# A change to a kernel

A Trainium2 kernel in raw Bass. Each change is traced through the code before it is run; then its result is given, and at the end why.

## The inputs

From the reference program:

~~~python
D_MODEL = 1024
BATCH = 1
SEQ = 1024
DEPTH = 1
ATT_HEADS = 8
ATT_HEAD_DIM = 64
ATT_WIDTH = ATT_HEADS * ATT_HEAD_DIM
Q_BLOCK = 128
FORGET_BIAS_CENTER = 2.0
GM_GROUPS = 4
GM_GROUP_DIM = 128
GM_WIDTH = GM_GROUPS * GM_GROUP_DIM
GM_CHUNK = 128
PEER_HEADS = 8
PEER_KEY_DIM = 256
PEER_HALF = PEER_KEY_DIM // 2
N_KEYS = 128
N_EXPERTS = N_KEYS * N_KEYS
PEER_TOPK = 16
PEER_TOK_BLOCK = 128
IN_COLS = 3 * ATT_WIDTH + ATT_HEADS + 2 * GM_WIDTH + 2 * D_MODEL
SPLIT_POINTS = (ATT_WIDTH, 2 * ATT_WIDTH, 3 * ATT_WIDTH, 3 * ATT_WIDTH + ATT_HEADS,
                3 * ATT_WIDTH + ATT_HEADS + 2 * GM_WIDTH,
                3 * ATT_WIDTH + ATT_HEADS + 2 * GM_WIDTH + D_MODEL)
EPS = 1e-6
kernel_name = "fox_gmlp_peer_adaln_hybrid"
_drawn_inputs = setup_inputs
def setup_inputs(seed: int = 0) -> dict:
    key = jax.random.key(seed)
    ks = jax.random.split(key, 20)
    nrm = jax.random.normal
    L, D = DEPTH, D_MODEL
    return {
        "x": nrm(ks[0], (BATCH, SEQ, D), jnp.float32),
        "c": nrm(ks[1], (BATCH, D), jnp.float32),
        "w_mod": nrm(ks[2], (L, D, 6 * D), jnp.float32) * (0.5 * D ** -0.5),
        "b_mod": nrm(ks[3], (L, 6 * D), jnp.float32) * 0.02,
        "norm1_g": 1.0 + 0.05 * nrm(ks[4], (L, D), jnp.float32),
        "w_in": nrm(ks[5], (L, D, IN_COLS), jnp.float32) * D ** -0.5,
        "b_forget": FORGET_BIAS_CENTER + 0.5 * nrm(ks[6], (L, ATT_HEADS), jnp.float32),
        "ln_v_g": 1.0 + 0.05 * nrm(ks[7], (L, GM_WIDTH), jnp.float32),
        "w_spatial": nrm(ks[8], (L, GM_GROUPS, GM_CHUNK, GM_CHUNK), jnp.float32) * GM_CHUNK ** -0.5,
        "b_spatial": 1.0 + 0.1 * nrm(ks[9], (L, GM_GROUPS, GM_CHUNK), jnp.float32),
        "w_branch_a": nrm(ks[10], (L, ATT_WIDTH, D), jnp.float32) * ATT_WIDTH ** -0.5,
        "w_branch_b": nrm(ks[11], (L, GM_WIDTH, D), jnp.float32) * GM_WIDTH ** -0.5,
        "w_out": nrm(ks[12], (L, D, D), jnp.float32) * D ** -0.5,
        "norm2_g": 1.0 + 0.05 * nrm(ks[13], (L, D), jnp.float32),
        "w_query": nrm(ks[14], (L, D, PEER_HEADS * PEER_KEY_DIM), jnp.float32) * D ** -0.5,
        "sub_keys": nrm(ks[15], (L, PEER_HEADS, 2, N_KEYS, PEER_HALF), jnp.float32) * PEER_HALF ** -0.5,
        "expert_u": nrm(ks[16], (L, N_EXPERTS, D), jnp.float32) * D ** -0.5,
        "expert_v": nrm(ks[17], (L, N_EXPERTS, D), jnp.float32) * PEER_HEADS ** -0.5,
        "final_g": 1.0 + 0.05 * nrm(ks[18], (D,), jnp.float32),
    }
def setup_inputs(seed=0):
    import zlib
    import numpy as np
    out = dict(_drawn_inputs(seed))
    spreads = {}
    factors = {'b_mod': 3.358,
     'norm1_g': 4.522,
     'b_forget': 2.716,
     'ln_v_g': 8.0,
     'b_spatial': 4.318,
     'norm2_g': 14.066}
    for name, (base, spread) in spreads.items():
        noise = np.random.default_rng([zlib.crc32(name.encode()), seed]).standard_normal(out[name].shape)
        drawn = base * np.exp(spread * noise) if base else spread * noise
        out[name] = __import__('jax').numpy.asarray(drawn.astype(out[name].dtype))
    for name, factor in factors.items():
        out[name] = (out[name] * factor).astype(out[name].dtype)
    return out
~~~

## The kernel

This version passes the check below. Parts that the changes do not touch are left out, as marked.

~~~python
from contextlib import ExitStack
import concourse.bass as bass
from concourse import mybir
F32 = mybir.dt.float32
F32R = mybir.dt.float32r
BF16 = mybir.dt.bfloat16
F16 = mybir.dt.float16
U32 = mybir.dt.uint32
ALU = mybir.AluOpType
ACT = mybir.ActivationFunctionType
AX = mybir.AxisListType
P = 128
D = 1024
SEQ = 1024
KD = D // P
TT = SEQ // P
HALF = 512
NH, DH = 8, 64
AW = NH * DH
GG, GD = 4, 128
GW = GG * GD
PH, TOPK, NKEYS = 8, 16, 128
PHALF = 128
NEXP = NKEYS * NKEYS
EPS = 1e-6
# ... lines 26 to 30 left out
GATHERED = 3
DENSE = SEQ - GATHERED * P
HD = DENSE // 2
# ... lines 34 to 41 left out
        self.nc, self.ctx, self.kept = nc, ctx, KEEP
        self.early, self.early_sems = ExitStack(), []
        self.second, self.second_sems = ExitStack(), []
        self.psum = ctx.enter_context(nc.psum_tensor("psum", [P, 8, HALF], F32))
        self.bank = [self.psum[:, n, :] for n in range(8)]
    def sem(self, name, lasting=False):
        stack, sems = {False: (self.early, self.early_sems), RETRIEVE: (self.second, self.second_sems)}.get(lasting, (None, None))
        s = (stack or self.ctx).enter_context(self.nc.semaphore(name))
        if stack:
            sems.append(s)
        return s
# ... lines 53 to 74 left out
    def at(self, name, kb, shape, dt=F32):
        return self.nc.alloc_sbuf_tensor_at(name, shape, dt, offset=BASE + int(kb * KB))
# ... lines 77 to 86 left out
        self.hi = core.at(name + "_hi", kb_hi, shape, F32R)
        self.lo = core.at(name + "_lo", kb_lo, shape, F32R)
# ... lines 89 to 91 left out
    def __init__(self, core, tag, raw, hi, lo, cw=CW, free=4, lasting=False):
# ... lines 93 to 100 left out
    def load(self, sp, s, i, parts, ahead=False):
        if not ahead:
            sp.wait_ge(self.hi_done[s], i + 1)
            sp.wait_ge(self.lo_done[s], i + 1)
        for k, src in parts:
            n = src.shape[0] // P
            sp.dma_start(self.raw[s][:, k:k + n, :], src.rearrange("(k p) n -> p k n", p=P)).then_inc(self.loaded[s], 16)
# ... lines 108 to 121 left out
    def channels_unit(self, nc, pe, bank, s, nb, x, half, unit, kbs=range(KD), xk=0):
# ... lines 123 to 147 left out
        self.xs, self.xn = xs, core.at(f"{tag}_xn", kb_xn, [P, TT, D])
        self.squares = core.at(f"{tag}_squares", kb_squares, [P, D])
        self.tmp = [core.at(f"{tag}_tmp{k}", kb_tmp + 2 * k, [P, HALF]) for k in range(4)]
        self.ss, self.root, self.rstd = (core.at(f"{tag}_s{k}", kb_sums + k / 8, [P, TT]) for k in range(3))
        self.ss_done, self.ms_done, self.root_done, self.xn_done, self.turned, self.affine, self.halved, self.saved = (
            core.sem(f"{tag}_{n}") for n in ("ss_done", "ms_done", "root_done", "xn_done", "turned", "affine", "halved", "saved"))
    def square(self, nc, act, x_in=None):
        for t in range(TT):
            if x_in is not None and t % 4 == 0:
                act.wait_ge(x_in[t // 4], 16)
            if t:
                act.drain()
            nc.scalar.activation(self.squares[:], self.xs[:, t, :], ACT.Square, accum_out=self.ss[:, t:t + 1])
        act.drain().then_inc(self.ss_done, 1)
        act.wait_ge(self.ms_done, 1)
        nc.scalar.activation(self.root[:], self.ss[:], ACT.Sqrt).then_inc(self.root_done, 1)
# ... lines 164 to 175 left out
        self.nc, self.core, self.t = nc, core, t
        self.x, self.w_a, self.w_b, self.w_out, self.x2_dram = x, w_a, w_b, w_out, x2_dram
# ... lines 178 to 183 left out
        self.part = [core.at(f"mg_part{k}", 160 + 2 * k, [P, HALF]) for k in range(4)]
        self.gates = t.gate_dram.rearrange("(a n) t -> n a t", a=2)
        self.xs = [core.at(f"ro_xs{k}", 64 + 4 * k, [P, D]) for k in range(3)]
        self.xn = [core.at(f"ro_xn{k}", 76 + 4 * k, [P, D]) for k in range(2)]
        self.g1, self.scaled, self.squares = (core.at(f"ro_{n}", 84 + 4 * k, [P, D]) for k, n in enumerate(("g1", "scaled", "squares")))
        self.tmp = [core.at(f"ro_tmp{k}", 184 + 4 * k, [P, KD, P]) for k in range(2)]
        self.ss, self.root, self.rstd = (core.at(f"ro_s{k}", 192 + k / 8, [P, TT]) for k in range(3))
# ... lines 191 to 195 left out
        self.out_products, self.tile_read, self.g_in = core.sem("ro_products"), core.sem("ro_tile_read"), core.sem("ro_g_in")
        self.x_in, self.x2_stored = core.sems("ro_x_in", 3), core.sems("ro_x2_stored", 3)
        self.x2_done, self.squared, self.averaged, self.rooted, self.xn_done, self.turned, self.affine, self.halved = (
            core.sem(f"ro_{n}") for n in ("x2_done", "squared", "averaged", "rooted", "xn_done", "turned", "affine", "halved"))
# ... lines 200 to 288 left out
        def square(tile):
            act.wait_ge(self.x2_done, tile + 1)
            nc.scalar.activation(self.squares[:], self.xs[tile % 3][:], ACT.Square, accum_out=self.ss[:, tile:tile + 1])
            act.drain().then_inc(self.squared, 1)
            act.wait_ge(self.averaged, tile + 1)
            nc.scalar.activation(self.root[:, tile:tile + 1], self.ss[:, tile:tile + 1], ACT.Sqrt).then_inc(self.rooted, 1)
# ... lines 295 to 402 left out
def front(nc, core, t, x, c_in, b_mod, norm1_g, norm2_g, ln_v_g, b_forget, norm, ring, ring_g, w_in, w_mod, w_spatial, b_spatial,
# ... lines 404 to 411 left out
    root, rstd = core.at("gm_root", 194.375, [P, TT]), core.at("gm_rstd", 194.5, [P, TT])
# ... lines 413 to 415 left out
    rows = core.at("pr_rows", 100, [P, P])
# ... lines 417 to 422 left out
    PIECES = [(0, HALF), (HALF, D), (D, D + HALF), (D + HALF, 2 * D - CW), (2 * D - CW, 2 * D)]
# ... lines 424 to 427 left out
    x_in, pr_wm_in = core.sems("pr_x_in", 2), core.sems("pr_wm_in", len(PIECES))
    norm_units = [(k, half) for half in range(2) for k in range(KD)]
    staged_r = [core.at(f"pj_staged_r{k}", 160 + 2 * k, [P, HALF], F32R) for k in range(4)]
    stored, qk_hi = core.sems("pj_stored", 4, True), core.sem("pj_qk_hi")
# ... lines 432 to 436 left out
    multiplied, summed, gates_ready, gates_turned, rows_ready = (
        core.sem(f"gm_{n}") for n in ("multiplied", "summed", "gates_ready", "gates_turned", "rows_ready"))
    groups = [("u", COL_U, 2, 4), ("gv", COL_GV, 2, TT), ("f", COL_F, 1, 2), ("v", COL_V, 2, TT), ("qk", 0, 4, 4)]
    slots = [(kind, col + CW * c, c, per) for kind, col, n, per in groups for c in range(n)]
    first = [sum(slot[3] for slot in slots[:n]) for n in range(len(slots) + 1)]
# ... lines 442 to 454 left out
    mx, neg, total, inv = (core.at(f"at_s{n}", 193 + n / 8, [P, 4]) for n in range(4))
    q_in, k_in, decay_in = core.sems("at_q_in", 2), core.sems("at_k_in", 2), core.sems("at_decay_in", 2)
    scored, logits, shifted, exped, prob_turned, copied_a, copied_v, weighed, normed = (
        core.sem(f"at_{n}") for n in ("scored", "logits", "shifted", "exped", "turned", "copied_a", "copied_v",
                                      "weighed", "normed"))
# ... lines 460 to 473 left out
    with nc.Block() as block:
# ... lines 475 to 893 left out
        def _(act):
# ... lines 895 to 966 left out
            def exp(u):
# ... lines 968 to 971 left out
                nc.scalar.activation(prob[u % 4][:, 0:n], prob[u % 4][:, 0:n], ACT.Exp, bias=neg[:, u % 4:u % 4 + 1],
                                     scale=DH ** -0.5, accum_out=total[:, u % 4:u % 4 + 1]).then_inc(exped, 1)
# ... lines 974 to 994 left out
            for n in range(8):
                to = slice((n % 2) * HALF, (n % 2 + 1) * HALF)
# ... lines 997 to 1030 left out
class Ahead:
# ... lines 1032 to 1034 left out
        self.nc, self.core, self.t, self.h = nc, core, t, h
        self.u_rows = expert_u[0].rearrange("(i j) d -> j i d", j=NKEYS)
        self.dram = core.dram("ahead_dram", [self.BLOCKS, P, 2, HD])
        self.un_in, self.stored = core.sems("ah_un_in", 2, True), core.sems("ah_stored", 2, True)
        self.turned, self.hi_out, self.left, self.lo_out, self.hidden, self.gelued = (
            core.sem(f"ah_{n}", True) for n in ("turned", "hi_out", "left", "lo_out", "hidden", "gelued"))
    def place_heads(self):
        at = self.core.at
# ... lines 1043 to 1047 left out
        at = self.core.at
# ... lines 1049 to 1054 left out
    def load(self, sp, n, m):
        sp.wait_ge(self.turned, n * 2 + 2)
        sp.dma_start(self.un[m][:], self.u_rows[:, bass.ds(n * 8 + 7, 1), :].rearrange("j a d -> j (a d)")).then_inc(self.un_in[m], 16)
# ... lines 1058 to 1060 left out
    def turn(self, pe, n, m, pair):
# ... lines 1062 to 1064 left out
        for q in range(2):
            pe.wait_ge(self.lo_out, n * 2 + (q + 1))
            for k in range(4):
                kb = 4 * q + k
# ... lines 1069 to 1076 left out
    def hide(self, pe, n, m, half):
        pe.wait_ge(self.lo_out, n * 2 + 4)
        pe.wait_ge(self.gelued, n * 2 + (half + 1))
        to = slice(half * HD, (half + 1) * HD)
        ops = [(a[:, k, :], b[:, k, to]) for a, b in ((self.ut_lo[m], self.h.hi), (self.ut_hi[m], self.h.lo), (self.ut_hi[m], self.h.hi))
# ... lines 1082 to 1085 left out
    def upper(self, act, n, m):
        for q in range(2):
            act.wait_ge(self.turned, n * 2 + (q + 5))
            act.wait_ge(self.hidden, n * 2 + (4 if n < self.HEADS else 2))
            self.nc.scalar.activation(self.ut(self.ut_hi, m, q), self.turn_bank[q].rearrange("p (k n) -> p k n", k=4),
                                      ACT.Copy).then_inc(self.hi_out, 1)
    def lower(self, act, n, m):
        for q in range(2):
            act.wait_ge(self.left, n * 2 + (q + 1))
            self.nc.scalar.activation(self.ut(self.ut_lo, m, q), self.turn_bank[q].rearrange("p (k n) -> p k n", k=4),
                                      ACT.Copy).then_inc(self.lo_out, 1)
    def gelu(self, act, n, half, first=False):
        act.wait_ge(self.hidden, n * 2 + (half + 5))
        if not first:
            act.wait_ge(self.stored[half], n * 16)
        self.nc.scalar.activation(self.g[half][:], self.hide_bank[half][:, 0:HD], ACT.Gelu_apprx_tanh).then_inc(self.gelued, 1)
# ... lines 1102 to 1107 left out
def retrieve(nc, core, t, ring, sk, sk_in, w_query, h, pick_i, pick_j, gate, ahead, h_rows):
# ... lines 1109 to 1137 left out
    with nc.Block() as block:
# ... lines 1139 to 1201 left out
        def _(pe):
# ... lines 1203 to 1211 left out
            def scores(h, half):
                pe.wait_ge(q_copied, h * U + 2 * half + 2)
                for m in range(2 * half, 2 * half + 2):
                    pe.wait_ge(sc_copied, 4 + h * U + m - 1)
                    for k in range(4):
                        tt, p = 2 * m + k // 2, k % 2
# ... lines 1218 to 1319 left out
        def _(dve):
# ... lines 1321 to 1335 left out
            def search(h, s, parts=1):
                for part in range(parts):
# ... lines 1338 to 1340 left out
                    rows = [(tt, p) for tt in range(TT // parts * part, TT // parts * (part + 1)) for p in range(2)]
# ... lines 1342 to 1401 left out
            def conclude_last(h):
                at = slice(h * TOPK, (h + 1) * TOPK)
                rows = last_hot[:].rearrange("p q k a b -> p (q k) a b")
# ... lines 1405 to 1410 left out
                for p, pick in enumerate((pick_i, pick_j)):
                    first, second = (last_hot[:, p, :, a, :].rearrange("p (t k) b -> p t k b", t=TT) for a in range(2))
# ... lines 1413 to 1434 left out
class Scatter:
    G = 16
    def __init__(self, nc, core, t, ahead):
        self.nc, self.core, self.t, self.ahead = nc, core, t, ahead
# ... lines 1439 to 1452 left out
        self.stored = core.sems("sc_stored", 2)
    GATE_SCALE = 2.0 ** 15
    def prepare(self, pick_i, pick_j, gate, g_row, g_gate):
        nc, core, t = self.nc, self.core, self.t
# ... lines 1457 to 1495 left out
    def vector(self, dve):
        nc = self.nc
        keys = self.iota[:].unsqueeze(1).to_broadcast([P, self.G // 2, NKEYS, 2])
        for g in range(self.GROUPS):
            s = g % 2
            if g >= 2:
                dve.wait_ge(self.placed, g - 1)
            nc.vector.tensor_tensor(self.hot_j[s][:], keys, self.pairs(self.jt, g), ALU.is_equal)
            nc.vector.tensor_tensor(self.hot_i[s][:], keys, self.pairs(self.it, g), ALU.is_equal)
            dve.drain()
            nc.vector.tensor_tensor(self.hot_g[0][s][:], self.hot_j[s][:], self.pairs(self.gp[0], g), ALU.mult)
            nc.vector.tensor_tensor(self.hot_g[1][s][:], self.hot_j[s][:], self.pairs(self.gp[1], g), ALU.mult).then_inc(self.hot_dve, 1)
# ... lines 1508 to 1534 left out
    def scalar(self, act):
# ... lines 1536 to 1538 left out
        for g in range(self.GROUPS):
            tile = g // self.NG
            s = tile % 2
            if g % self.NG == 0 and tile >= 2:
                act.wait_ge(self.stored[s], tile // 2 * 16)
            for q in range(self.G // 4):
                act.wait_ge(self.copied, 4 * g + q + 1)
                b0 = (g % self.NG) * self.G + q * 4
                self.nc.scalar.activation(self.w[s][:, :, b0:b0 + 4], self.core.bank[4 + q].rearrange("p (t j) -> p j t", t=4), ACT.Copy,
                                          scale=1.0 / self.GATE_SCALE).then_inc(self.evicted, 1)
# ... lines 1549 to 1553 left out
    def sync(self, sp, next_u):
# ... lines 1555 to 1557 left out
        for g in range(self.GROUPS):
# ... lines 1559 to 1565 left out
            if g % self.NG == self.NG - 1:
                sp.wait_ge(self.evicted, 4 * (g + 1))
                sp.dma_start(self.t.w_dram[:, :, tile:tile + 1, :].rearrange("c j b n -> j c (b n)"),
                             self.w[tile % 2][:].rearrange("p (c e) t -> p c (e t)", e=2)).then_inc(self.stored[tile % 2], 16)
    def stored_all(self, eng):
        for s in range(2):
            eng.wait_ge(self.stored[s], self.TILES // 2 * 16)
def experts(nc, core, t, expert_u, expert_v, h, h_rows, acc, g_row, g_gate, ahead, scatter, end):
    PRIME = 24
    NSTEP = NKEYS // 2
    NB = DENSE // t.WB
    NKEPT = 4
    KEPT = NKEPT // 2
    NU = DENSE // P - KEPT
    PERIOD = 4
    PER = 4 * PERIOD - 2
    ROWS = 2 * GATHERED
    SLOTS = 2 * ROWS
    un = core.at("ex_un", 188, [P, 2, D])
    vn = core.at("ex_vn", 164, [P, 4, HALF])
    vh = Halves(core, "ex_v", 172, 180, [P, 4, HALF])
# ... lines 1587 to 1593 stand in the diff
    row = [core.at(f"ex_row{s}", 199.5 + s / 16, [P, 2 * ROWS], U32) for s in range(3)]
    dot, act_dot, coef = (core.at(f"ex_{n}", 199.6875 + k / 16, [P, ROWS]) for k, n in enumerate(("dot", "act_dot", "coef")))
    u_rows = expert_u[0].rearrange("(i j) d -> j i d", j=NKEYS)
    v_rows = expert_v[0].rearrange("(i j) d -> j i d", j=NKEYS)
    gates = g_gate[:].rearrange("p n g -> p (n g)")
    un_in, vn_in, w_in = core.sem("ex_un_in"), core.sem("ex_vn_in"), core.sems("ex_w_in", 2)
    u_row_in, v_row_in = core.sems("ex_u_row_in", 3), core.sems("ex_v_row_in", 3)
    turned, u_hi, u_lo, v_hi, v_lo, hidden, gelued, weighed, c_hi, c_lo, summed, added = (
        core.sem(f"ex_{n}") for n in ("turned", "u_hi", "u_lo", "v_hi", "v_lo", "hidden", "gelued", "weighed", "c_hi", "c_lo",
                                      "summed", "added"))
    row_used, dotted, dot_gelued, pre_in, cleared, indexed, carried = (
        core.sem(f"ex_{n}") for n in ("row_used", "dotted", "dot_gelued", "pre_in", "cleared", "indexed", "carried"))
    g_rows = g_row[:].rearrange("p n g -> p (n g)")
    def units(j):
        return 2 if j % PERIOD == PERIOD - 1 else 4
    def before(i, j, n):
        return i * PER + (j // PERIOD * PER + 4 * (j % PERIOD) + n)
    def c_set(j):
# ... lines 1612 to 1617 stand in the diff
        return [("turn", 0), ("share", 0), ("turn", 1), ("kept", 0), ("turn", 2), ("share", 1), ("turn", 3), ("kept", 1), ("share", 2)
                ] if turns == 4 else [("turn", 0), ("share", 0), ("turn", 1), ("kept", 0), ("share", 1), ("kept", 1), ("share", 2)
                ] if turns == 2 else [("share", 0), ("kept", 0), ("share", 1), ("kept", 1), ("share", 2)]
    def rows_in(c, k):
        return c * 32 + 16 * (k // 3 + 1)
    def ut(hh, e, k, n=1):
        at = slice(DENSE + e * P, DENSE + (e + 1) * P)
        return hh[:, k, at] if n == 1 else hh[:, k:k + n, at]
    def load_u(sp, i, j, first=False):
# ... lines 1627 to 1630 left out
    def load_v(sp, i, j):
        sp.wait_ge(v_hi, i * PERIOD + (j + PRIME))
        sp.wait_ge(v_lo, i * PERIOD + (j + PRIME))
        sp.dma_start(vn[:], v_rows[:, bass.ds(i * (2 * PERIOD) + j // 2 * 4, 4), j % 2 * HALF:(j % 2 + 1) * HALF]).then_inc(vn_in, 16)
# ... lines 1635 to 1640 left out
        for half in range(2):
            sp.dma_start(pre[half][:], ahead.dram[bass.ds(i, 1), :, half, :].rearrange("a e t -> e (a t)")).then_inc(pre_in, 16)
    NI = NSTEP // PERIOD - 1
    ALL_HIDDEN = before(NI, PERIOD - 1, units(PERIOD - 1)) + PRIME
    HIDE_BANKS, TURN_BANKS, SHARE_BANKS, at = [], [], [], 0
# ... lines 1646 to 1656 left out
    LAST_SHARE_BANKS, at = {0: SHARE_BANKS[0]}, units(2) + units(3) + NU
    for j in range(1, PERIOD):
        at += units(j + 2) if j < PERIOD - 2 else 0
        LAST_SHARE_BANKS[j] = [(at + n) % 4 for n in range(NU)]
        at += NU
    SECOND_BANKS = (1, 3, 0, 2)
    with nc.Block() as block:
        @block.sync
        def _(sp):
# ... lines 1666 to 1674 left out
            for half in range(2):
                sp.wait_ge(ahead.stored[half], ahead.BLOCKS * 16)
            def step(i, j):
                load_u(sp, i, j + 3)
                load_w(sp, i * PERIOD + (j + 3), (j + 1) % 2)
                load_v(sp, i, j + 1)
                if j == 0:
                    load_pre(sp, i)
            with sp.Fori(0, NI) as i:
                for j in range(PERIOD):
# ... lines 1685 to 1692 stand in the diff
            u_all, v_all = expert_u[0], expert_v[0]
            def gather(all_rows, to, s, col, done):
                nc.gpsimd.indirect_dma_start(to[:], None, all_rows, bass.IndirectOffsetOnAxis(row[s][:, col:col + 1], 0)).then_inc(done, 16)
            def refill(c, s, slot, all_rows, to, col, done):
# ... lines 1697 to 1701 left out
            def rows(c, s, last=False):
# ... lines 1703 to 1720 left out
        def _(pe):
            pe.sem_inc(turned, PRIME)
            pe.sem_inc(hidden, PRIME)
            pe.sem_inc(summed, PRIME)
            scatter.tensor(pe)
            def turn(i, j, q, bank):
                if q == 0:
                    pe.wait_ge(un_in, i * (PERIOD * 16) + (j * 16 + 16))
                for k in range(4):
                    kb = (q % 2) * 4 + k
                    last = nc.tensor.transpose(core.bank[bank][:, k * P:(k + 1) * P], un[:, q // 2, kb * P:(kb + 1) * P], t.ident[:])
                last.then_inc(turned, 1)
            def hide(n, bank):
                e, half = n // 2, n % 2
                ops = [(ut(a, e, k), b[:, k, half * HD:(half + 1) * HD])
                       for a, b in ((h.lo, h.hi), (h.hi, h.lo), (h.hi, h.hi)) for k in range(KD)]
# ... lines 1737 to 1749 stand in the diff
            def freed(i, unit):
                kind, j, n = unit
                if kind == "hide":
                    pe.wait_ge(gelued, before(i, j, n + 1 + PRIME))
                elif kind == "turn":
                    pe.wait_ge(u_lo, before(i, j, n + 1 + PRIME))
# ... lines 1756 to 1763 stand in the diff
                    freed(i, unit)
                    held.append((bank, (kind, step_of, n)))
                    return bank
                if hiding:
                    u_split(i, j + 2)
                    for n in range(units(j + 2)):
                        hide(n, take("hide", j + 2, n))
                pe.wait_ge(c_lo, i * (4 * PERIOD) + (4 * (j // 2 * 2 + 2) + PRIME))
                pe.wait_ge(v_hi, i * PERIOD + (j + 1 + PRIME))
                pe.wait_ge(v_lo, i * PERIOD + (j + 1 + PRIME))
                for kind, n in order(units(j + 3) if turning else 0):
# ... lines 1775 to 1783 stand in the diff
                turn(0, 0, q, q)
            for j in range(2):
                u_split(0, j)
                for n in range(4):
                    hide(n, n)
                for q in range(4):
                    bank = SECOND_BANKS[q] if j else q
# ... lines 1791 to 1793 left out
            LATEST = [(0, ("turn", 2, 2)), (1, ("share", -1, 1)), (2, ("turn", 2, 3)), (3, ("share", -1, 2))]
            with pe.Fori(0, NI) as i:
                held = list(LATEST)
                for j in range(PERIOD):
# ... lines 1798 to 1805 stand in the diff
            act.sem_inc(v_hi, PRIME)
            act.sem_inc(gelued, PRIME)
            act.sem_inc(c_hi, PRIME)
            scatter.scalar(act)
            def split_u(i, j, banks, quads=None):
                for q in quads or range(units(j)):
                    act.wait_ge(turned, before(i, j, q + 1 + PRIME))
                    nc.scalar.activation(ut(h.hi, q // 2, (q % 2) * 4, 4), core.bank[banks[q]].rearrange("p (k n) -> p k n", k=4),
                                         ACT.Copy).then_inc(u_hi, 1)
            def split_v(c):
# ... lines 1816 to 1835 stand in the diff
                        act.wait_ge(hidden, before(i, j, n + 1 + PRIME))
                        if n < 2:
                            act.wait_ge(c_lo, i * (4 * PERIOD) + (4 * j + (n - 1 if j % 2 else n - 3) + PRIME))
                        elif j % 2 == 0:
                            act.wait_ge(c_lo, i * (4 * PERIOD) + (4 * j + n - 1 + PRIME))
                        nc.scalar.activation(x(j, n)[:], core.bank[banks[n]][:, 0:HD], ACT.Gelu_apprx_tanh).then_inc(gelued, 1)
                    if j % 2 == 0:
                        upper(i, j, n)
            def gelu_dots(c, part):
                act.wait_ge(dotted, c * 2 + (part + 1))
                to = slice(3 * part, 3 * part + 3)
# ... lines 1847 to 1872 stand in the diff
            for half in range(2):
                act.wait_ge(ahead.stored[half], ahead.BLOCKS * 16)
            first_gelu()
            split_u(0, 1, range(4))
            gelu_dots(0, 0)
            for n in range(4):
                upper(0, 0, n, True)
# ... lines 1880 to 1892 stand in the diff
            dve.sem_inc(u_lo, PRIME)
            dve.sem_inc(v_lo, PRIME)
            dve.sem_inc(c_lo, PRIME)
            dve.sem_inc(added, PRIME)
# ... lines 1897 to 1899 left out
            nc.vector.memset(core.psum[:, 4:8, :].rearrange("p b n -> p (b n)"), 0.0).then_inc(cleared, 1)
            def split_u(i, j, q, bank):
                dve.wait_ge(u_hi, before(i, j, q + 1 + PRIME))
                nc.vector.tensor_tensor(ut(h.lo, q // 2, (q % 2) * 4, 4), core.bank[bank].rearrange("p (k n) -> p k n", k=4),
                                        ut(h.hi, q // 2, (q % 2) * 4, 4).bitcast(F32), ALU.subtract).then_inc(u_lo, 1)
            def split_v(c):
                dve.wait_ge(v_hi, c + (1 + PRIME))
                nc.vector.tensor_tensor(vh.lo[:], vn[:], vh.hi[:].bitcast(F32), ALU.subtract).then_inc(v_lo, 1)
            def row_dot(c, k):
                dve.wait_ge(u_row_in[k % 3], rows_in(c, k))
                nc.vector.tensor_tensor_reduce(out=u_row[k % 3][:], in0=u_row[k % 3][:], in1=h_rows[:, k % 3, :], scale=1.0,
                                               scalar=0.0, op0=ALU.mult, op1=ALU.add, accum_out=dot[:, k:k + 1]).then_inc(row_used, 1)
                if k % 3 == 2:
                    dve.drain().then_inc(dotted, 1)
            def row_add(c, k):
                if k % 3 == 0:
                    dve.wait_ge(dot_gelued, c * 2 + (k // 3 + 1))
                    nc.vector.tensor_tensor(coef[:, k:k + 3], act_dot[:, k:k + 3], gates[:, bass.ds(c * ROWS + k, 3)], ALU.mult)
                    dve.drain()
                to = acc[:, DENSE // P + k % 3, :]
# ... lines 1920 to 1929 stand in the diff
                if n == 0:
                    dve.wait_ge(w_in[s], i * (PERIOD // 2 * 16) + (j // 2 * 16 + 16))
                if n < units(j):
# ... lines 1933 to 1935 left out
                g = x(j, n, first)[:].rearrange("p (b t) -> p b t", t=t.WB)
                nc.vector.tensor_tensor(g, g, w[s][:, half * NB // 2:(half + 1) * NB // 2, e * t.WB:(e + 1) * t.WB],
                                        ALU.mult).then_inc(weighed, 1)
# ... lines 1939 to 1944 left out
            def shares(i, j, banks, turns, rows=True):
                c, n, done = i * PERIOD + j, 0, 0
                for kind, n in order(len(turns)):
                    if kind == "turn":
                        split_u(i, j + 3, n, turns[n])
                    elif kind == "share" and j >= 0:
                        to = acc[:, KEPT + n, j % 2 * HALF:(j % 2 + 1) * HALF]
                        dve.wait_ge(summed, c * NU + (n + 1 + PRIME))
                        nc.vector.tensor_tensor(to, core.bank[banks[n]], to, ALU.add).then_inc(added, 1)
                    if rows and (kind, n) in (("turn", 0), ("share", 0), ("turn", 3)) or rows and len(turns) < 4 and (kind, n) == ("share", 1):
                        pair(c + 2, done)
                        done += 1
                if rows:
                    for k in range(done, 3):
                        pair(c + 2, k)
                dve.drain()
            def hides(i, j, rows=True):
# ... lines 1962 to 1972 left out
            dve.wait_ge(scatter.stored[0], scatter.TILES // 2 * 16)
# ... lines 1974 to 1986 left out
            def step(i, j, banks, turns, hiding=True):
                c = i * PERIOD + j
                shares(i, j, banks, turns)
                if j % 2:
                    for n in range(4):
                        lower(i, j + 2, n)
                split_v(c + 1)
                if hiding:
                    hides(i, j)
            step(0, -1, None, SECOND_BANKS)
            with dve.Fori(0, NI) as i:
# ... lines 1998 to 2059 stand in the diff
            if k == 0:
                dve.wait_ge(self.g_in[1], 16)
            dve.drain()
# ... lines 2063 to 2086 stand in the diff
        core = Core(nc, ctx)
        t = core
        t.ident, t.ident_bf = core.keep("ident", [P, P]), core.keep("ident_bf", [P, P], BF16)
        t.mask, t.tri = core.keep("mask", [P, P], BF16), core.keep("tri", [P, P])
# ... lines 2091 to 2097 left out
        t.gate_rows = core.dram("gate_rows", [2, D])
        t.qk_dram, t.gate_dram = core.dram("qk_dram", [2, 2 * AW, SEQ]), core.dram("gate_dram", [2 * D, SEQ])
        h1 = Halves(core, "h1", 0, 32, [P, KD, SEQ])
        xs = core.at("xs1", 128, [P, TT, D])
# ... lines 2102 to 2112 left out
        t.x2_dram = core.dram("x2_dram", [SEQ, D])
        middle = Middle(nc, core, t, x[0], w_branch_a, w_branch_b, w_out, y, yb_hi, yb_lo, m, h2, t.x2_dram)
        ring_q = WeightRing(core, "rt", (0, 8), (16, 24), (64, 72), lasting=RETRIEVE)
        sk, sk_in = core.at("rt_sk", 24, [P, 2 * PH, PHALF]), core.sem("rt_sk_in", lasting=RETRIEVE)
# ... lines 2117 to 2138 left out
        acc = core.at("acc", 0, [P, TT, D])
        end = Finish(nc, core, t, final_g, acc, out)
# ... lines 2141 to 2157 left out
~~~

## The check

Each version is built for the chip and then run in the instruction-level simulator with its race detector on. The run must end, and the outputs must be finite and agree with the reference within bounds. A version can fail by a data race, a semaphore race, a deadlock, NaN or inf, wrong values, a read of memory that it has not written, or a refusal by the build. The simulator fills memory that was never written with NaN and refuses most reads of bytes that still belong to an earlier tile.

## Change 1, to the kernel above

~~~diff
--- before.py
+++ after.py
@@ -1587,7 +1587,9 @@
     w = [core.at(f"ex_w{s}", 84 + 5 * s, [P, NB, 2 * t.WB]) for s in range(2)]
     act_out = [core.at(f"ex_g{s}", 196 + 1.25 * s, [P, HD]) for s in range(2)]
     c_hi_at, c_lo_at = ([[core.at(f"ex_c_{n}{s}{e}", kb, [P, DENSE], F32R) for e, kb in enumerate(kbs)] for s, kbs in enumerate(sets)]
-                        for n, sets in (("hi", ((64, 66.5), (74, 76.5), (0, 2.5))), ("lo", ((69, 71.5), (79, 81.5), (5, -3.875)))))
+                        for n, sets in (("hi", ((64, 66.5), (74, 76.5), (0, 2.5), (188, 190.5))),
+                                       ("lo", ((69, 71.5), (79, 81.5), (5, -3.875), (193, 84)))))
+    LAST_SET = 3
     pre = [core.at(f"ex_pre{k}", kb, [P, HD]) for k, kb in enumerate((-1.375, 94))]
     u_row = [core.at(f"ex_u_row{k}", 140 + 4 * k, [P, D]) for k in range(3)]
     v_row = [core.at(f"ex_v_row{k}", 152 + 4 * k, [P, D]) for k in range(3)]
@@ -1612,6 +1614,8 @@
         return 1 if j % 2 else j % PERIOD
     def x(j, n, first=False):
         return act_out[n % 2] if n < 2 or (not first and j % 2 == 0) else pre[n % 2]
+    def late_v(c):
+        return (h.hi[:, 0:2, :], h.lo[:, 0:2, :]) if c else (h.hi[:, 2:4, :], h.hi[:, 4:6, :])
     def v_flat(v):
         return v[:].rearrange("p (k a) n -> p k (a n)", a=2)
     def order(turns):
@@ -1685,8 +1689,10 @@
                     step(i, j)
             step(NI, 0)
             load_v(sp, NI, 2)
+            sp.wait_ge(hidden, ALL_HIDDEN)
+            end.load_first(sp)
             load_v(sp, NI, 3)
-            sp.wait_ge(hidden, ALL_HIDDEN)
+            sp.wait_ge(summed, (NSTEP - 2) * NU + PRIME)
             end.sync(sp)
         @block.gpsimd
         def _(pool):
@@ -1737,13 +1743,13 @@
                 for m, (lhsT, rhs) in enumerate(ops):
                     last = nc.tensor.matmul(core.bank[bank][:, 0:HD], lhsT, rhs, start=m == 0, stop=m == len(ops) - 1)
                 last.then_inc(hidden, 1)
-            def share(s, tt, out, kept, v):
-                ops = [(a[s if e < 2 else 1][e % 2][:, tt * P:(tt + 1) * P], b(e))
+            def share(s, odd, tt, out, kept, v, done=None):
+                ops = [(a[s if e < 2 else odd][e % 2][:, tt * P:(tt + 1) * P], b(e))
                        for a, b in ((c_lo_at, v[0]), (c_hi_at, v[1]), (c_hi_at, v[0])) for e in range(4)]
                 for m, (lhsT, rhs) in enumerate(ops):
                     last = nc.tensor.matmul(out, lhsT, rhs, start=m == 0 and not kept, stop=m == len(ops) - 1, skip_group_check=kept)
-                if not kept:
-                    last.then_inc(summed, 1)
+                if done is not None:
+                    last.then_inc(done, 1)
             def u_split(i, j):
                 pe.wait_ge(u_hi, before(i, j, units(j) + PRIME))
                 pe.wait_ge(u_lo, before(i, j, units(j) + PRIME))
@@ -1756,8 +1762,8 @@
                 else:
                     pe.wait_ge(added, i * (PERIOD * NU) + (j * NU + n + 1 + PRIME))
             in_turn = [lambda e: vh.hi[:, e, :], lambda e: vh.lo[:, e, :]]
-            at_end = [lambda e: h.hi[:, e // 2, e % 2 * HALF:(e % 2 + 1) * HALF], lambda e: h.lo[:, e // 2, e % 2 * HALF:(e % 2 + 1) * HALF]]
-            def step(i, j, held, hiding=True, turning=True, v=in_turn):
+            at_end = [[lambda e, part=part: part[:, e // 2, e % 2 * HALF:(e % 2 + 1) * HALF] for part in late_v(c)] for c in range(2)]
+            def step(i, j, held, hiding=True, turning=True, v=in_turn, odd=1, kept_done=None):
                 s, dh = c_set(j // 2 * 2), j % 2
                 def take(kind, step_of, n):
                     bank, unit = held.pop(0)
@@ -1775,9 +1781,9 @@
                     if kind == "turn":
                         turn(i, j + 3, n, take("turn", j + 3, n))
                     elif kind == "share":
-                        share(s, KEPT + n, core.bank[take("share", j, n)], False, v)
+                        share(s, odd, KEPT + n, core.bank[take("share", j, n)], False, v, summed)
                     else:
-                        share(s, n, core.bank[4 + 2 * n + dh], True, v)
+                        share(s, odd, n, core.bank[4 + 2 * n + dh], True, v, kept_done)
             pe.wait_ge(ahead.lo_out, 2 * ahead.BLOCKS + 2)
             pe.wait_ge(ahead.gelued, 2 * ahead.BLOCKS + 2)
             for q in range(4):
@@ -1798,8 +1804,10 @@
                     step(i, j, held)
                 assert held == [(b, (kind, j + PERIOD, n)) for b, (kind, j, n) in LATEST]
             held = list(LATEST)
-            for j in range(PERIOD):
-                step(NI, j, held, j < PERIOD - 2, j < PERIOD - 3, at_end if j == PERIOD - 1 else in_turn)
+            step(NI, 0, held)
+            step(NI, 1, held, turning=False)
+            step(NI, 2, held, False, False, at_end[0], LAST_SET)
+            step(NI, 3, held, False, False, at_end[1], LAST_SET, end.kept)
         @block.scalar
         def _(act):
             act.sem_inc(u_hi, PRIME)
@@ -1816,20 +1824,20 @@
                 act.wait_ge(vn_in, c * 16 + 16)
                 act.wait_ge(summed, c * NU + PRIME)
                 nc.scalar.activation(vh.hi[:], vn[:], ACT.Copy).then_inc(v_hi, 1)
-            def split_last_v():
-                act.wait_ge(vn_in, NSTEP * 16)
+            def split_late_v(c):
+                act.wait_ge(vn_in, (NSTEP - 1 + c) * 16)
                 act.wait_ge(hidden, ALL_HIDDEN)
-                nc.scalar.activation(h.hi[:, 0:2, :], v_flat(vn), ACT.Copy).then_inc(v_hi, 1)
+                nc.scalar.activation(late_v(c)[0], v_flat(vn), ACT.Copy).then_inc(v_hi, 1)
             def first_gelu():
                 for n in range(4):
                     act.wait_ge(hidden, n + 1 + PRIME)
                     if n == 3:
                         scatter.stored_all(act)
                     nc.scalar.activation(x(0, n, True)[:], core.bank[n][:, 0:HD], ACT.Gelu_apprx_tanh).then_inc(gelued, 1)
-            def upper(i, j, n, first=False):
+            def upper(i, j, n, first=False, to=None):
                 e, half = n // 2, n % 2
                 act.wait_ge(weighed, i * (4 * PERIOD) + (4 * j + n + 1 + PRIME))
-                nc.scalar.activation(c_hi_at[c_set(j)][e][:, half * HD:(half + 1) * HD], x(j, n, first)[:], ACT.Copy).then_inc(c_hi, 1)
+                nc.scalar.activation(c_hi_at[to or c_set(j)][e][:, half * HD:(half + 1) * HD], x(j, n, first)[:], ACT.Copy).then_inc(c_hi, 1)
             def gelu(i, j, banks):
                 for n in range(4):
                     if n < units(j):
@@ -1847,26 +1855,20 @@
                 nc.scalar.activation(act_dot[:, to], dot[:, to], ACT.Gelu_apprx_tanh).then_inc(dot_gelued, 1)
             def indices(c, s, n=2 * ROWS):
                 nc.scalar.activation(row[s][:, 0:n], g_rows[:, bass.ds(c * ROWS, n)], ACT.Copy).then_inc(indexed, 1)
-            def step(i, j, turns=None, rows=True, hides=None, last=False):
+            def step(i, j, turns, hides):
                 c = i * PERIOD + j
-                if turns:
-                    split_u(i, j + 3, turns, range(2))
-                if rows:
-                    gelu_dots(c + 2, 0)
-                if turns and len(turns) == 4:
+                split_u(i, j + 3, turns, range(2))
+                gelu_dots(c + 2, 0)
+                if len(turns) == 4:
                     split_u(i, j + 3, turns, range(2, 4))
-                if j % 2 and not last:
+                if j % 2:
                     act.wait_ge(summed, i * (PERIOD * NU) + ((j + 1) * NU + PRIME))
                     for n in range(4):
                         upper(i, j + 2, n)
-                if not last:
-                    split_v(c + 1)
-                if rows:
-                    gelu_dots(c + 2, 1)
-                if turns:
-                    indices(c + 3, (j + 1) % 2, ROWS if isinstance(i, int) and c + 3 == NSTEP - 1 else 2 * ROWS)
-                if hides:
-                    gelu(i, j + 3, hides)
+                split_v(c + 1)
+                gelu_dots(c + 2, 1)
+                indices(c + 3, (j + 1) % 2, ROWS if isinstance(i, int) and c + 3 == NSTEP - 1 else 2 * ROWS)
+                gelu(i, j + 3, hides)
             indices(0, 2)
             indices(0, 0)
             split_u(0, 0, range(4))
@@ -1880,13 +1882,17 @@
             gelu_dots(0, 1)
             indices(1, 1)
             gelu(0, 1, range(4))
-            step(0, -1, SECOND_BANKS, True, HIDE_BANKS[0])
+            step(0, -1, SECOND_BANKS, HIDE_BANKS[0])
             with act.Fori(0, NI) as i:
                 for j in range(PERIOD):
-                    step(i, j, TURN_BANKS[j], True, HIDE_BANKS[(j + 1) % PERIOD])
-            step(NI, 0, TURN_BANKS[0], True, HIDE_BANKS[1])
-            step(NI, 1)
-            split_last_v()
+                    step(i, j, TURN_BANKS[j], HIDE_BANKS[(j + 1) % PERIOD])
+            step(NI, 0, TURN_BANKS[0], HIDE_BANKS[1])
+            for n in range(4):
+                upper(NI, 3, n, to=LAST_SET)
+            gelu_dots(NSTEP - 1, 0)
+            split_late_v(0)
+            split_late_v(1)
+            gelu_dots(NSTEP - 1, 1)
             end.scalar(act)
         @block.vector
         def _(dve):
@@ -1920,10 +1926,10 @@
                 dve.wait_ge(v_row_in[k % 3], rows_in(c, k))
                 nc.vector.scalar_tensor_tensor(out=to, in0=v_row[k % 3][:], scalar=coef[:, k:k + 1], in1=to,
                                                op0=ALU.mult, op1=ALU.add).then_inc(row_used, 1)
-            def lower(i, j, n, first=False):
-                e, to = n // 2, slice(n % 2 * HD, (n % 2 + 1) * HD)
+            def lower(i, j, n, first=False, s=None):
+                e, to, s = n // 2, slice(n % 2 * HD, (n % 2 + 1) * HD), s or c_set(j)
                 dve.wait_ge(c_hi, i * (4 * PERIOD) + (4 * j + n + 1 + PRIME))
-                nc.vector.tensor_tensor(c_lo_at[c_set(j)][e][:, to], x(j, n, first)[:], c_hi_at[c_set(j)][e][:, to].bitcast(F32),
+                nc.vector.tensor_tensor(c_lo_at[s][e][:, to], x(j, n, first)[:], c_hi_at[s][e][:, to].bitcast(F32),
                                         ALU.subtract).then_inc(c_lo, 1)
             def weigh(i, j, n, first=False):
                 e, half, s = n // 2, n % 2, j % 2
@@ -1998,62 +2004,83 @@
                 for j in range(PERIOD):
                     step(i, j, SHARE_BANKS[j], TURN_BANKS[j])
             step(NI, 0, SHARE_BANKS[0], TURN_BANKS[0])
-            c = NI * PERIOD + 1
+            def lower_late_v(c):
+                dve.wait_ge(v_hi, NSTEP - 1 + c + PRIME)
+                nc.vector.tensor_tensor(late_v(c)[1], v_flat(vn), late_v(c)[0].bitcast(F32), ALU.subtract).then_inc(v_lo, 1)
+            for n in range(4):
+                lower(NI, 3, n, s=LAST_SET)
+            lower_late_v(0)
             shares(NI, 1, LAST_SHARE_BANKS[1], ())
-            for n in range(4):
-                lower(NI, 3, n)
-            split_v(c + 1)
+            lower_late_v(1)
             for k in range(3):
                 row_add(NSTEP - 1, 3 + k)
-            dve.wait_ge(v_hi, NSTEP + PRIME)
-            nc.vector.tensor_tensor(h.lo[:, 0:2, :], v_flat(vn), h.hi[:, 0:2, :].bitcast(F32), ALU.subtract).then_inc(v_lo, 1)
-            shares(NI, 2, LAST_SHARE_BANKS[2], (), False)
-            def add_last(n):
-                to = acc[:, KEPT + n, HALF:D]
-                dve.wait_ge(summed, (NSTEP - 1) * NU + (n + 1 + PRIME))
-                nc.vector.tensor_tensor(to, core.bank[LAST_SHARE_BANKS[PERIOD - 1][n]], to, ALU.add).then_inc(added, 1)
-            end.vector(dve, add_last)
+            dve.drain()
+            def add_share(j, n):
+                to = acc[:, KEPT + n, j % 2 * HALF:(j % 2 + 1) * HALF]
+                dve.wait_ge(summed, (NI * PERIOD + j) * NU + (n + 1 + PRIME))
+                return nc.vector.tensor_tensor(to, core.bank[LAST_SHARE_BANKS[j][n]], to, ALU.add).then_inc(added, 1)
+            end.vector(dve, add_share)
 class Finish:
-    ORDER = (5, 6, 7, 2, 3, 4, 0, 1)
-    LOADS = (0, 2, 3, 5, 6, 8)
-    ADDS = {2: (0,), 3: (1,), 4: (2,)}
+    ORDER = (5, 6, 7, 2, 0, 3, 1, 4)
+    FIRST, LOADS = 4, (0, 2, 3, 4, 5, 6, 7, 8)
     def __init__(self, nc, core, t, final_g, acc, out):
         self.nc, self.core, self.t, self.final_g, self.acc, self.out = nc, core, t, final_g, acc, out
-        self.xs = [core.at(f"fi_xs{n}", kb, [P, size, D]) for n, (kb, size) in enumerate(((40, 6), (104, 2)))]
+        self.xs = [core.at(f"fi_xs{n}", kb, [P, size, D]) for n, (kb, size) in enumerate(((56, 2), (104, 2), (172, 4)))]
         self.g2, self.fg = core.at("fi_g2", 112, [P, D]), core.at("fi_fg", 116, [P, D])
-        self.squares = core.at("fi_squares", 120, [P, D])
-        self.ss, self.root, self.inv = (core.at(f"fi_s{k}", 124 + k / 8, [P, TT]) for k in range(3))
+        self.squares, self.gated = core.at("fi_squares", 120, [P, D]), core.at("fi_gated", 128, [P, HALF])
+        self.ss, self.root, self.inv, self.ss_right = (core.at(f"fi_s{k}", 124 + k / 8, [P, TT]) for k in range(4))
         self.x_in, self.g_in = core.sems("fi_x_in", len(self.LOADS) - 1), core.sems("fi_g_in", 2)
-        self.summed, self.squared, self.averaged, self.rooted, self.normed, self.stored = (
-            core.sem(f"fi_{n}") for n in ("summed", "squared", "averaged", "rooted", "normed", "stored"))
+        self.summed, self.squared, self.averaged, self.rooted, self.normed, self.stored, self.kept = (
+            core.sem(f"fi_{n}") for n in ("summed", "squared", "averaged", "rooted", "normed", "stored", "kept"))
     def x(self, k, n=1):
-        tiles, k = (self.xs[0], k) if k < 6 else (self.xs[1], k - 6)
+        tiles, k = (self.xs[min(k // 2, 2)], k % 2 if k < 4 else k - 4)
         return tiles[:, k, :] if n == 1 else tiles[:, k:k + n, :]
+    def load(self, sp, n):
+        k, size = self.LOADS[n], self.LOADS[n + 1] - self.LOADS[n]
+        c = self.ORDER[k]
+        src = self.t.x2_dram[c * P:(c + size) * P, :]
+        sp.dma_start(self.x(k, size), src if size == 1 else src.rearrange("(t p) d -> p t d", p=P)).then_inc(self.x_in[n], 16)
+    def load_first(self, sp):
+        sp.dma_start(self.g2[:], self.t.gate_rows[1:2, :].to_broadcast([P, D])).then_inc(self.g_in[0], 16)
+        for n in range(3):
+            self.load(sp, n)
+        sp.dma_start(self.fg[:], self.final_g.rearrange("(a d) -> a d", a=1).to_broadcast([P, D])).then_inc(self.g_in[1], 16)
     def sync(self, sp):
-        sp.dma_start(self.g2[:], self.t.gate_rows[1:2, :].to_broadcast([P, D])).then_inc(self.g_in[0], 16)
-        for load, (k, end) in enumerate(zip(self.LOADS, self.LOADS[1:])):
-            c, n = self.ORDER[k], end - k
-            src = self.t.x2_dram[c * P:(c + n) * P, :]
-            sp.dma_start(self.x(k, n), src if n == 1 else src.rearrange("(t p) d -> p t d", p=P)).then_inc(self.x_in[load], 16)
-        sp.dma_start(self.fg[:], self.final_g.rearrange("(a d) -> a d", a=1).to_broadcast([P, D])).then_inc(self.g_in[1], 16)
+        for n in range(3, len(self.LOADS) - 1):
+            self.load(sp, n)
         for k, c in enumerate(self.ORDER):
             sp.wait_ge(self.normed, k + 1)
             sp.dma_start(self.out[0, c * P:(c + 1) * P, :], self.x(k)).then_inc(self.stored, 16)
         sp.wait_ge(self.stored, TT * 16)
-    def vector(self, dve, add_last):
-        nc, acc = self.nc, self.acc
-        def total(k):
+    LEFT, RIGHT, WHOLE = slice(0, HALF), slice(HALF, D), slice(0, D)
+    def vector(self, dve, add_share):
+        nc, acc, core = self.nc, self.acc, self.core
+        def total(k, to):
             c = self.ORDER[k]
-            moe = self.core.psum[:, 4 + 2 * c:6 + 2 * c, :].rearrange("p b n -> p (b n)") if c < 2 else acc[:, c, :]
-            nc.vector.tensor_tensor(acc[:, c, :], moe, self.g2[:], ALU.mult)
-            for n in self.ADDS.get(k, ()):
-                add_last(n)
+            if c < 2:
+                if to == self.RIGHT:
+                    dve.wait_ge(self.kept, c + 1)
+                moe, gated = core.bank[4 + 2 * c + (to == self.RIGHT)], self.gated[:]
+            else:
+                moe = gated = acc[:, c, to]
+            nc.vector.tensor_tensor(gated, moe, self.g2[:, to], ALU.mult)
             dve.drain()
             dve.wait_ge(self.x_in[max(n for n, at in enumerate(self.LOADS) if at <= k)], 16)
-            nc.vector.tensor_tensor(self.x(k), self.x(k), acc[:, c, :], ALU.add).then_inc(self.summed, 1)
+            nc.vector.tensor_tensor(self.x(k)[:, to], self.x(k)[:, to], gated, ALU.add).then_inc(self.summed, 1)
+        def right(k):
+            c = self.ORDER[k]
+            if c >= 2:
+                add_share(3, c - 2)
+                dve.drain()
+            total(k, self.RIGHT)
         def average(k):
-            dve.wait_ge(self.squared, k + 1)
-            nc.vector.tensor_scalar(self.ss[:, k:k + 1], self.ss[:, k:k + 1], 1.0 / D, EPS, ALU.mult, ALU.add).then_inc(self.averaged, 1)
+            dve.wait_ge(self.squared, k + 1 if k < 3 else k + 6)
+            at = slice(k, k + 1)
+            if k < 3:
+                nc.vector.tensor_scalar(self.ss[:, at], self.ss[:, at], EPS, None, ALU.add).then_inc(self.averaged, 1)
+            else:
+                nc.vector.scalar_tensor_tensor(out=self.ss[:, at], in0=self.ss[:, at], scalar=EPS, in1=self.ss_right[:, at],
+                                               op0=ALU.add, op1=ALU.add).then_inc(self.averaged, 1)
         def norm(k):
             dve.wait_ge(self.rooted, k + 1)
             nc.vector.reciprocal(self.inv[:, k:k + 1], self.root[:, k:k + 1])
@@ -2063,24 +2090,52 @@
             nc.vector.scalar_tensor_tensor(out=self.x(k), in0=self.x(k), scalar=self.inv[:, k:k + 1], in1=self.fg[:],
                                            op0=ALU.mult, op1=ALU.mult).then_inc(self.normed, 1)
         dve.wait_ge(self.g_in[0], 16)
-        for k in range(TT + 3):
+        add_share(2, 0)
+        total(0, self.WHOLE)
+        total(1, self.WHOLE)
+        add_share(2, 1)
+        average(0)
+        total(2, self.WHOLE)
+        average(1)
+        norm(0)
+        total(3, self.LEFT)
+        average(2)
+        norm(1)
+        total(4, self.LEFT)
+        total(5, self.LEFT)
+        norm(2)
+        add_share(2, 2)
+        total(6, self.LEFT)
+        total(7, self.LEFT)
+        for k in range(3, TT + 2):
             if k < TT:
-                total(k)
-            if 2 <= k < TT + 2:
-                average(k - 2)
-            if k >= 3:
-                norm(k - 3)
+                right(k)
+            if 4 <= k < TT + 1:
+                average(k - 1)
+            if k >= 5:
+                norm(k - 2)
     def scalar(self, act):
-        for k in range(TT + 1):
+        nc = self.nc
+        def square(piece, k, to, ss):
+            act.wait_ge(self.summed, piece + 1)
+            if piece:
+                act.drain()
+            nc.scalar.activation(self.squares[:, to], self.x(k)[:, to], ACT.Square, scale=D ** -0.5, accum_out=ss[:, k:k + 1])
+            act.drain().then_inc(self.squared, 1)
+        def root(k):
+            act.wait_ge(self.averaged, k + 1)
+            nc.scalar.activation(self.root[:, k:k + 1], self.ss[:, k:k + 1], ACT.Sqrt).then_inc(self.rooted, 1)
+        for k in range(3):
+            square(k, k, self.WHOLE, self.ss)
+        for k in range(3, TT):
+            if k < 6:
+                root(k - 3)
+            square(k, k, self.LEFT, self.ss)
+        for k in range(3, TT + 1):
             if k < TT:
-                act.wait_ge(self.summed, k + 1)
-                if k:
-                    act.drain()
-                self.nc.scalar.activation(self.squares[:], self.x(k), ACT.Square, accum_out=self.ss[:, k:k + 1])
-                act.drain().then_inc(self.squared, 1)
-            if k:
-                act.wait_ge(self.averaged, k)
-                self.nc.scalar.activation(self.root[:, k - 1:k], self.ss[:, k - 1:k], ACT.Sqrt).then_inc(self.rooted, 1)
+                square(k + 5, k, self.RIGHT, self.ss_right)
+            if k >= 4:
+                root(k - 1)
 def decoder_layer(nc, x, c, w_mod, b_mod, norm1_g, w_in, b_forget, ln_v_g, w_spatial, b_spatial, w_branch_a, w_branch_b,
           w_out, norm2_g, w_query, sub_keys, expert_u, expert_v, final_g, out):
     with ExitStack() as ctx:
~~~

### Trace

1. Hunks in order.
 - Fourth coefficient set: hi at 188 and 190.5, lo at 193 and 84, with `LAST_SET = 3`.
 - `late_v` names parts of `h`.
 - SP: the `hidden` wait and `end.load_first` move ahead of `load_v(sp, NI, 3)`, and a `summed` wait is added.
 - PE: `share` takes `odd` and `done`, `at_end` becomes two pairs, and the last four steps are written out.
 - ACT: `split_late_v`, `upper(..., to=)`, a simpler `step`, and a new tail.
 - DVE: `lower(..., s=)`, `lower_late_v`, `add_share`.
 - `Finish`: new `ORDER`, `LOADS`, x tiles at 56, 104 and 172, `gated` at 128, `ss_right`, `kept`, and half-row pieces.

2. Space of set 3. DENSE = 1024 - 384 = 640, so a row takes 2.5 KiB. Set 3 covers 188–190.5, 190.5–193, 193–195.5 and 84–86.5. The first three lie in `un` (188–196), below `act_out` at 196. The fourth lies in `w[0]` (84–89).

3. Is `un` still read when ACT writes 188? The last turn is `turn(NI, 3, q)`, with `units(3)` = 2. ACT `step(NI, 0, ...)` runs `split_u(i, j + 3, turns, range(2))`, which waits `turned` for both units, and only then `upper(NI, 3, n, to=LAST_SET)`. The last `load_u` is that of `step(NI, 0)`, which the turn awaited through `un_in`. DVE writes 193 only after `c_hi`. Closed.

4. Is `w[0]` dead when `lower(NI, 3, 2)` writes 84? `weigh` uses `s = j % 2`, so step 3 reads `w[1]`. The last `w[0]` reader is the weigh of (NI, 2), earlier on DVE. `load_w(sp, i * PERIOD + (j + 3), (j + 1) % 2)` at (NI, 0) targets slot 1. Further, `lower` waits `c_hi`, which waited `weighed` of step 3. Closed.

5. The removed `summed` wait before the last `upper` protected set 1, which steps 0 and 1 share. Set 3 has no reader before `step(NI, 2, ..., LAST_SET)`. Both last PE steps wait c_lo >= NI*16 + 16 + PRIME, which includes all four `lower(NI, 3, n)`. For them e >= 2 selects set 3 and e < 2 selects set 2. Correct operands.

6. Late v. NSTEP = 64, NI = 15. `split_late_v(0)` waits vn_in >= 63*16, met by load 62; `split_late_v(1)` waits 64*16. `v_hi` goes 62 → 63 → 64 above PRIME. `lower_late_v` waits 63 and 64, PE steps 2 and 3 wait 63 and 64, and `load_v(NI, 3)` waits 63 on both semaphores, so `vn` is not overwritten early. The shape [P,2,1024] matches `v_flat(vn)`; e maps to `[e // 2, e % 2]`, as flattened.

7. Late v destinations. Pair 0 is h.hi tiles 2:4 and 4:6; pair 1 is h.hi 0:2 and h.lo 0:2. ACT waits `ALL_HIDDEN` first, and DVE follows through `v_hi`. The placement of `h` is not printed. The old tail kept h.hi[0:2] and h.lo[0:2] live beside x tiles at 40 and 104, which fits h.hi at 32–64 and h.lo at 96–128. Pair 0 is then 40–56, the new x tiles 56–64 and 104–112, `g2` to `squares` 112–124. Disjoint on that reading.

8. Does the new queue order deadlock? ACT runs `gelu_dots(63, 0)` (dotted >= 127) before `split_late_v(0)`, while DVE runs `lower_late_v(0)` before `shares(NI, 1)`. If `row_dot(63, 0..2)` were inside those shares, there would be a cycle. The bodies of `pair` and `hides` are left out. In the steady loop ACT does `gelu_dots(c+2, 0)` before `split_v` and part 1 after it, and the printed tail after `pair(63, k)` is only `row_add(63, 3 + k)`. `pair` therefore must cover `row_add(c, k)` and `row_dot(c, 3 + k)`, and `hides`, which has a `rows` flag, the previous adds and the next first dots. `step(NI, 0)` with hiding then gives dotted 127 before `lower_late_v(0)`. No cycle on this reading.

9. Rest of that chain: `split_late_v(1)` needs load 63, which needs `lower_late_v(0)`, already past. `shares(NI, 1)` needs `dot_gelued` 127, given before ACT's late splits, and `summed` from PE step 1, which needs c_lo NI*16+8 and v counts of 62. `gelu_dots(63, 1)` needs the dots in those shares. `row_add(63, 3)` then needs 128. All advance.

10. Second loads. x tiles 4..7 go to 172–188, over `vh`. SP waits summed >= 62*3 + PRIME, so steps 0..61 are complete. `order` ends every step with share 2, and the Trainium skill (TensorE) says matmuls complete in program order, so the kept shares of step 61 are also done with `vh`. Steps 62 and 63 read only `h`. Seven loads have seven semaphores; k = 7 picks load 6.

11. Kept PSUM. PE step 2 writes banks 4 and 6, step 3 writes 5 and 7. `ORDER[4]` = 0: `total(4, LEFT)` reads bank 4 after `add_share(2, 1)`, whose matmul follows kept 0. `ORDER[6]` = 1: bank 6 is read after `add_share(2, 2)`, which follows kept 1. The right halves wait `kept` >= 1 and >= 2, incremented only in step 3. The skill page on PSUM requires separation by bank, and PE is then on 5, 7 or a bank freed by `added`. Closed.

12. Does the finish overwrite set 2 at 0–7.5, in acc tiles 0 and 1, while step 3 reads it? The results for c < 2 go to `gated` at 128–130, not `acc`. That address is probably the row operand read by `row_dot`; all dots precede it on DVE, and the `dve.drain()` before `end.vector` stands between. Reuse of `gated` by 4L, 6L, 4R and 6R has another `total` with a drain between. Closed.

13. Share banks: step 3's share n takes the oldest held banks, whose reuse waits on `added`. DVE adds (2,0), (2,1), (2,2) before any (3,n), without needing step 3. Right halves take c = 2, 0, 3, 1, 4 against PE order share0, kept0, share1, kept1, share2. In order. Each `add_share(3, ...)` is followed by a drain; (2,0), (2,1) and (2,2) have drains of other totals before their tiles are multiplied.

14. ACT/DVE handshake. `summed` pieces: 0,1,2 whole, 3..7 left, 8..12 right. `norm(0)` needs root 0, which comes after square 2: total 2 is already issued. `norm(1)` needs root 1 after square 3L: issued. `norm(2)` needs root 2 after 4L: issued. Middle, k = 5: right 5, `average(4)` needs squared 10 = piece 9 = right 4; `norm(3)` needs root 3, after square 4R. Last: k = 8 gives `average(7)` at squared 13 and `norm(6)`; k = 9 gives `norm(7)`. No wait looks forward.

15. Arithmetic. `scale=D ** -0.5` inside Square gives x²/D, so adding EPS is the mean square; for k >= 3 the left and right sums are added. `ss_right` is written by ACT before the drained `squared`. Operands are fp32 in SBUF. The immediates in `tensor_scalar` and `scalar_tensor_tensor` fit the skill's scalar-operand rule.

16. Weighing: every new overlap has a closing wait. The riskiest is the queue exchange of step 8, closed by the dots of `hides` in `step(NI, 0)`, inferred rather than printed; the next is set 3 over `un`, closed by `act.wait_ge(turned, ...)`. The forecast is a pass, with some doubt for unprinted bodies.

Verdict before the run: it passes the check (chance of passing: 88 in 100).

### Result

The version passed the check. It also gave the right result on a Trainium2 chip.

## Why change 1 passed

A near version failed with a data race:

~~~text
PsumBankConflict: PSUM bank conflict (core 0): DVE READ(psum) and the earlier PE WRITE(psum) both use PSUM bank 6, partitions 0-31, and nothing orders them: the earlier instruction is PE instruction #17647 and engine DVE is only synchronized with PE instructions through #17635.
Prior Instruction I-16502 :  PE Matmult out=[dt.float32@psum_set+3072:[[4096, 128], [1, 512]]] in=[dt.float32r@h2_hi_97_set+3584:[[8192, 128], [1, 512]], dt.float32r@ex_c_hi31_12132_set+128:[[640, 128], [1, 128]]] start_tensor_calc=False stop_tensor_calc=True tile_size=(128, 128) tile_position=(0, 0) 
[cut]
~~~

From that version to this one:

~~~diff
--- before.py
+++ after.py
@@ -2105,7 +2105,6 @@
         total(5, self.LEFT)
         norm(2)
+        add_share(2, 2)
         total(6, self.LEFT)
-        add_share(2, 2)
-        dve.drain()
         total(7, self.LEFT)
         for k in range(3, TT + 2):
~~~

The tight place is bank 6, read by `total(6, self.LEFT)` for c = 1. PE step (NI, 2) writes it in `share(s, odd, n, core.bank[4 + 2 * n + dh], True, v, kept_done)` with n = 1. There `kept_done` is None, so this write increments nothing.

DVE can learn of it only from a later matmul that increments a semaphore, and the first such matmul is the last one of share 2. `order(0)` gives share 0, kept 0, share 1, kept 1, share 2. In this version `add_share(2, 2)` stands before `total(6, self.LEFT)` and waits for share 2's `summed`. The skill page on TensorE says matmuls start and complete in program order, so kept 1 is finished.

The near version read bank 6 first, when DVE had waited only for share 1. Its message fits exactly. The output at offset 3072 is bank 6, the operand `ex_c_hi31` is set 3 with e = 1, and `+128` is tile 1. PE #17647 is 12 matmuls after #17635, which is one share of 3 × 4 operations.

The deciding rule, from the message and the PSUM skill page, is that two engines on one bank and quadrant must be ordered.

Dropping `dve.drain()` there is safe. `total(6, self.LEFT)` contains a drain before `total(7, self.LEFT)` reads `acc` tile 4. Bank 4 has the same cover: `add_share(2, 1)` precedes `total(4, self.LEFT)`.

The trace in hindsight. The forecast was right. Step 11 decided it: bank 6 "is read after `add_share(2, 2)`, which follows kept 1". The near version's message confirms that this order is what counts. One sentence of step 11 is too strong: it puts PE "on 5, 7 or a bank freed by `added`" at every kept read. When `total(4, self.LEFT)` reads bank 4, DVE has waited only for share 1, so PE may still be writing bank 6 in kept 1 of step 2. That is harmless, because bank 6 is not the bank being read, and the order that step 11 gives for banks 4 and 6 holds. Step 16 ranked the queue exchange of step 8 as riskiest and did not name bank 6 there, though step 11 had closed it. Step 8 rested on the left-out bodies of `pair` and `hides`, step 7 on the unprinted placement of `h`, and step 12 on a guess about address 128. The pass settles in the simulator that there is no deadlock and no reported overlap; the chip run gave the right result.

To carry over. When a finishing phase reads accumulating PSUM banks between the last shares, check for each read that the semaphore count already waited for belongs to the last matmul that writes that bank, to a matmul or a drain issued after it on PE, or to an engine that had itself waited for one of these, above all where that write increments nothing itself.
